# A change to a kernel

A Trainium2 kernel in raw Bass for eight cores. Each change is traced through the code before it is run; then its result is given, and at the end why.

## The inputs

From the reference program:

~~~python
D_MODEL = 1024
BATCH = 1
SEQ = 1024
DEPTH = 1
CTX_LEN = 256
GRID_W = 64
MLA_HEADS = 16
QK_NOPE = 64
QK_ROPE = 32
V_DIM = 64
Q_LORA = 256
KV_LORA = 128
ROPE_PAIRS = QK_ROPE // 4
ROPE_BASE = 10000.0
Q_BLOCK = 128
ATTN_SCALE = (QK_NOPE + QK_ROPE) ** -0.5
D_INNER = 2 * D_MODEL
SSM_HEAD_DIM = 64
SSM_HEADS = D_INNER // SSM_HEAD_DIM
SSM_GROUPS = 8
D_STATE = 128
D_CONV = 5
CHUNK = 128
CONV_DIM = D_INNER + 2 * SSM_GROUPS * D_STATE
D_FF = 4 * D_MODEL
N_MOD = 6
EPS = 1e-6
IN_SPLITS = (Q_LORA, KV_LORA, QK_ROPE, D_INNER, CONV_DIM, 2 * SSM_HEADS, D_MODEL, D_MODEL)
D_IN_PROJ = Q_LORA + KV_LORA + QK_ROPE + D_INNER + CONV_DIM + 2 * SSM_HEADS + 2 * D_MODEL
kernel_name = "hybrid_mla_ssd_dit_block"
~~~

The reference program's inputs, by name, type and shape, before any split over the cores:

~~~text
x: float32 [1, 1024, 1024]
c: float32 [1, 1024]
ctx: float32 [1, 256, 1024]
c_ctx: float32 [1024]
norm1_g: float32 [1, 1024]
norm2_g: float32 [1, 1024]
w_mod: float32 [1, 1024, 6144]
b_mod: float32 [1, 6144]
w_in: float32 [1, 1024, 8672]
q_a_g: float32 [1, 256]
w_uq: float32 [1, 256, 1536]
kv_a_g: float32 [1, 128]
w_ukv: float32 [1, 128, 2048]
qk_q_g: float32 [1, 96]
qk_k_g: float32 [1, 96]
conv_w: float32 [1, 5, 4096]
conv_b: float32 [1, 4096]
dt_bias: float32 [1, 2, 32]
a_log: float32 [1, 2, 32]
d_skip: float32 [1, 2, 32]
ssm_norm_g: float32 [1, 2048]
w_proj_a: float32 [1, 1024, 1024]
w_proj_b: float32 [1, 2048, 1024]
w_out: float32 [1, 1024, 1024]
w_mlp1: float32 [1, 1024, 4096]
w_mlp2: float32 [1, 4096, 1024]
~~~

## The kernel

This version passes the check below. Parts that the changes do not touch are left out, as marked.

~~~python
from contextlib import ExitStack
import numpy as np
import concourse.bass as bass
from concourse import mybir
F32 = mybir.dt.float32
F32R = mybir.dt.float32r
ALU = mybir.AluOpType
ACT = mybir.ActivationFunctionType
AX_X = mybir.AxisListType.X
CORES = 8
P = 128
D = 1024
KD = D // P
NLAT, NCTX = 1024, 256
NTOK = NLAT + NCTX
LT, CT = NLAT // P, NCTX // P
NT = LT + CT
OWN = CT
MIRRORED = CORES // 2
BACK_ONLY = tuple(range(OWN + 1, OWN + 1 + CORES // 2))
STATE_TILES = tuple(t for t in range(NT) if t != OWN)
HEADS, NOPE, ROPE, VD = 16, 64, 32, 64
QKD = NOPE + ROPE
PAIRS = HEADS // 2
QL, KVL = 256, 128
DI = 2 * D
SH, GROUPS, DS = 32, 8, 128
R = SH // GROUPS
HP = DI // SH
GC = DI // GROUPS
TAPS = 5
PAD = TAPS // 2
TPAD = P + 2 * PAD
FF = 4 * D
EPS = 1e-6
# ... lines 36 to 45 left out
ITEM = D
PARTS = ((0, 0), (1, 0), (0, 1))
K_IDENT, K_MASKS, K_EDGE, K_SCAN = 0, P, 5 * P, 5 * P + 2 * NT * PAD
K_ALL = K_SCAN + NT * 2
def bcast(ap, *shape):
    return ap.to_broadcast([ap.shape[0], *shape])
class Chain:
    def __init__(self, eng, sem):
        self.eng, self.sem, self.n = eng, sem, 0
# ... lines 55 to 58 left out
class Ctx:
    def __init__(self, nc, io):
        self.nc, self.io = nc, io
    def sb(self, st, name, shape, dt=F32, side="left"):
        return st.enter_context(self.nc.sbuf_tensor(name, shape, dt, side=side))
    def banks(self, st, name):
        return st.enter_context(self.nc.psum_tensor(name, [P, 8, 512], F32))
    def sem(self, name):
        return self.nc.alloc_semaphore(name=name)
def root(pool, step, out, squares, width, minus_half):
    step(pool.tensor_scalar(squares, squares, 1.0 / width, EPS, ALU.mult, ALU.add))
# ... lines 70 to 87 stand in the diff
    with ExitStack() as st:
        sb = lambda n, s, dt=F32: k.sb(st, n, s, dt)
        sem = lambda n: k.sem("n_" + n)
# ... lines 91 to 125 stand in the diff
        @block.tensor
        def _(pe):
            pe.wait_ge(acted, 1)
            def products(j):
                b, half = divmod(j, 2)
                if b >= 2 and half == 0:
# ... lines 132 to 263 stand in the diff
KV_W = KVL + ROPE
# ... lines 265 to 271 stand in the diff
JOB_GROUP = NT + 1
JOBS_PER_GROUP = 3 * len(SEGS) + 1
TURN_CUTS = ((0, 4), (4, 8), (8, NT))
SEG_ALL = TURN_ALL = (0, 1, 2)
STATE_FIRST = XW_RING
def item_of(g, what):
    return SMALL_ITEMS + CQ_ITEMS + GROUP_ITEMS * g + ("xs0", "xs1", "B", "z0", "z1").index(what)
def job_of(g, ct, seg=0):
    return JOB_GROUP + JOBS_PER_GROUP * g + len(SEGS) * ct + seg
def turn_numbers():
# ... lines 282 to 289 left out
    return {x: n for n, x in enumerate(order)}
TURN = turn_numbers()
def ssd_params(k, st):
    sb = lambda n, s: k.sb(st, n, s)
    return ([sb(n, [P, 2 * SH]) for n in ("bias", "nega")]
            + [sb("skip2", [P, 2, SH]), sb("conv", [P, GROUPS, 4, TAPS + 1]), sb("gains", [P, GROUPS, 2]), sb("gT", [P, 3]), sb("gr", [P, ROPE])])
def load_params(k, act, params, par_in):
    io = k.io
    bias, nega, skip2, conv, gains, gT, gr = params
    loads = [(dst, src.partition_broadcast(P)) for dst, src in (
# ... lines 300 to 306 stand in the diff
    ident = const[:, K_IDENT:K_IDENT + P]
    masks = const[:, K_MASKS:K_EDGE].rearrange("p (m n) -> p m n", m=4)
    edge = const[:, K_EDGE:K_SCAN].rearrange("p (s t x) -> p s t x", s=2, t=NT)
    scan = const[:, K_SCAN:K_ALL]
    N = NT * 2 * SH
# ... lines 312 to 320 stand in the diff
        ones = sb("ones", [P, P])
        skip = sb("skip", [P, SH])
        W = sb("W", [P, NT, 2, SH])
# ... lines 324 to 327 left out
        cv = sb("cv", [P, 2, NTOK])
# ... lines 329 to 335 left out
        t1 = sb("t1", [P, 2, GC])
# ... lines 337 to 341 left out
        ps = k.banks(st, "ps_ssd")
        v, m, e, l, u_t, dA = (tk[:].rearrange("p t n -> p (t n)")[:, j * N:(j + 1) * N] for j in range(6))
        cs = xw[:].rearrange("p s n -> p (s n)")[:, 0:NT * KV_W].rearrange("p (t n) -> p t n", t=NT)
        cq = xw[:].rearrange("p s n -> p (s n)")[:, NT * KV_W:NT * KV_W + QL]
        cvf = cv[:].rearrange("p a n -> p (a n)")
        ka, kb = (cvf[:, j * LT * ROPE:(j + 1) * LT * ROPE].rearrange("p (t x) -> p t x", t=LT) for j in range(2))
# ... lines 348 to 354 stand in the diff
        dve_ok, act_ok, dec_mm, tab_ok, rs_c, sc_ok, ones_ok = (
            sem(n) for n in ("dve_ok", "act_ok", "dec_mm", "tab_ok", "rs_c", "sc_ok", "ones_ok"))
        halo_ok, conv_ok, xb_ok = sem("halo_ok"), sem("conv_ok"), sem("xb_ok")
        xw_ok, st_mm, xd_ok, dtx_ok, sr_ok, h_ok = (sem(n) for n in ("xw_ok", "st_mm", "xd_ok", "dtx_ok", "sr_ok", "h_ok"))
# ... lines 359 to 362 left out
        h = (hH, hL)
        w = (wH, wL)
        def piece(i, k_rows):
            return [t[:, i % FRONT_SPLIT].rearrange("p (k n) -> p k n", k=k_rows) for t in w]
        def wait_piece_used(eng, i):
            if i == 0:
                eng.wait_ge(first_used, 1)
            elif i < SMALL_ITEMS:
                eng.wait_ge(ring_mm, NT)
            elif i < SMALL_ITEMS + CQ_ITEMS:
                eng.wait_ge(ring_mm, JOB_CQ + 1)
            else:
                g, j = divmod(i - SMALL_ITEMS - CQ_ITEMS, GROUP_ITEMS)
                if j < 3:
                    eng.wait_ge(ring_mm, job_of(g, j, len(SEGS) - 1) + 1)
# ... lines 378 to 382 left out
            return ap.rearrange("p (a q x) -> p a q x", a=R // 2, x=HP)[:, :, 0:4:3]
        def group_heads(tab, g):
            return tab[:, :, g * R:(g + 1) * R]
# ... lines 386 to 397 stand in the diff
                    load(item_of(g, what))
                if g >= 1:
                    sp.wait_ge(ring_mm, job_of(g - 1, 3) + 1)
                else:
                    norm.wait_left(sp)
                sp.dma_start(wc[:].rearrange("p k n -> p (k n)"), io["w_c"][g]).then_inc(wc_in, 16)
                for what in ("z0", "z1"):
                    load(item_of(g, what))
        @block.tensor
        def _(pe):
            def ring(n):
                if n >= 3:
                    if n - 3 < NT:
                        pe.wait_ge(dt_ev, n - 2)
                    else:
                        pe.wait_ge(ring_ev, n - 3 - NT + 1)
                return ps[:, n % 3]
# ... lines 415 to 419 left out
            def small_part(t, a, b, halves=range(2)):
                for half, kk in ((half, kk) for half in halves for kk in range(KD // 2)):
                    k_all = half * KD // 2 + kk
                    ins = pe.matmul(ps[:, t % 3, 0:SMALL_W], h[a][:, k_all, t * P:(t + 1) * P], piece(half, KD // 2)[b][:, kk],
# ... lines 424 to 449 stand in the diff
                    pe.wait_ge(lo_ok, SMALL_ITEMS + half + 1)
                    wp = piece(SMALL_ITEMS + half, KD // 2)
                    for kk in range(KD // 2):
                        k_all = half * KD // 2 + kk
                        for a, b in PARTS:
                            ins = pe.matmul(o[:, 0:QL], h[a][:, k_all, OWN * P:(OWN + 1) * P], wp[b][:, kk],
                                            start=k_all == 0 and (a, b) == PARTS[0], stop=k_all == KD - 1 and (a, b) == PARTS[-1])
                ins.then_inc(ring_mm, 1)
            def stream(g, ct, segs=SEG_ALL):
                i = item_of(g, ("xs0", "xs1", "B")[ct])
                pe.wait_ge(lo_ok, i + 1)
                wp = piece(i, KD)
                for seg in segs:
# ... lines 463 to 468 left out
                    ins.then_inc(ring_mm, 1)
            def c_own(g):
# ... lines 471 to 474 left out
                ins.then_inc(ring_mm, 1)
            def z_own(g):
# ... lines 477 to 479 left out
                for half, what in enumerate(("z0", "z1")):
                    i = item_of(g, what)
                    pe.wait_ge(lo_ok, i + 1)
                    wp = piece(i, KD // 2)
                    for kk in range(KD // 2):
                        k_all = half * KD // 2 + kk
# ... lines 486 to 498 left out
            def decays():
# ... lines 500 to 502 left out
                for d, (end, own) in enumerate(((SLOW, UP), (SUP, LOW))):
                    pe.matmul(ps[:, 6 + d, 0:NT * SH], masks[:, end], three(dA)[:, :, d], start=True, stop=False)
                    pe.matmul(ps[:, 6 + d, 0:NT * SH], ones[:], three(u_t)[:, :, d], start=False, stop=True)
                    pe.matmul(ps[:, 6 + d, NT * SH:(NT + 1) * SH], masks[:, own], three(dA)[:, OWN, d], start=True, stop=True).then_inc(dec_mm, 1)
            def turn_rows(g, ct, cuts=TURN_ALL):
                what = ("xs0", "xs1", "B")[ct]
                pe.wait_ge(xb_ok, 4 * g + ct + 1)
                row = cv[:, (3 * g + ct) % 2]
                for j in cuts:
                    t0, t1_ = TURN_CUTS[j]
                    o = turn_bank(what, g, j)
                    for t in range(t0, t1_):
                        ins = pe.transpose(o[:, (t - t0) * P:(t - t0 + 1) * P], row[:, t * P:(t + 1) * P], ident)
                    ins.then_inc(turn_mm, 1)
            def state(g, begin=0, end=len(STATE_TILES)):
                if g >= 1 and begin == 0:
                    pe.wait_ge(t1_ok, g)
                for n in range(begin, end):
# ... lines 521 to 525 left out
                    lo = GC if t in BACK_ONLY else 0
# ... lines 527 to 596 left out
        def _(act):
            step = Chain(act, chain_a)
            def hi(i):
                act.wait_ge(raw_in[i % FRONT_RAW], 16 * (i // FRONT_RAW + 1))
                if i >= FRONT_SPLIT:
                    wait_piece_used(act, i - FRONT_SPLIT)
                act.activation(wH[:, i % FRONT_SPLIT], raw[:, i % FRONT_RAW], ACT.Copy).then_inc(hi_ok, 1)
# ... lines 604 to 612 left out
            def c_in(g):
# ... lines 614 to 618 left out
            def state_out(g):
# ... lines 620 to 622 left out
                act.activation(H[:], ps[:, 6], ACT.Copy).then_inc(h_ok, 1)
            def silu(g, ct):
                act.wait_ge(conv_ok, 4 * g + ct + 1)
                row = cv[:, (3 * g + ct) % 2] if ct < 3 else cvC[:]
                act.activation(row, row, ACT.Silu).then_inc(xb_ok, 1)
            def turned(*job):
# ... lines 629 to 631 left out
            def rows_turned(g, ct, cuts=TURN_ALL):
# ... lines 633 to 639 left out
                for j in cuts:
                    t0, t1_ = TURN_CUTS[j]
                    o = turned(what, g, j)
                    act.activation(tk[:, t0:t1_, ct * P:(ct + 1) * P], o[:, 0:(t1_ - t0) * P].rearrange("p (t n) -> p t n", n=P),
                                   ACT.Copy).then_inc(turn_ev, 1)
# ... lines 645 to 650 left out
            def compressed_norm():
# ... lines 652 to 654 left out
                act.activation(ss[:, 2], ss[:, 1], ACT.Exp, scale=-0.5).then_inc(rs_c, 1)
# ... lines 656 to 678 left out
            def u_out(g):
                o = turned("u", g, 0)
                for c in range(2):
                    ins = act.activation(uT[:, 2 * g + c], o[:, c * P:(c + 1) * P], ACT.Copy, scale=gains[:, g, c:c + 1])
                ins.then_inc(turn_ev, 1)
            def z_in(g):
                act.wait_ge(z_mm, g + 1)
# ... lines 686 to 702 stand in the diff
            act.activation(nega[:], nega[:], ACT.Exp).then_inc(act_ok, 1)
            hi(3)
            hi(item_of(0, "xs0"))
# ... lines 706 to 708 left out
            act.activation(l, e, ACT.Ln, bias=1.0).then_inc(act_ok, 1)
            act.wait_ge(ring_mm, JOB_CQ + 1)
            act.activation(cq, ps[:, JOB_CQ % 3, 0:QL], ACT.Copy).then_inc(ring_ev, 1)
            act.wait_ge(ring_ev, 1)
            hi(item_of(0, "xs1"))
            hi(item_of(0, "B"))
# ... lines 715 to 761 left out
        def _(dve):
            step = Chain(dve, chain_v)
            four = lambda a: a.rearrange("p (c d h) -> p c d h", c=NT, d=2)
            def small_out(t):
                dve.wait_ge(ring_mm, t + 1)
                o = ps[:, t % 3]
                dve.tensor_copy(cs[:, t], o[:, 0:KV_W])
                dve.tensor_tensor(v[:, t * 2 * SH:(t + 1) * 2 * SH], o[:, KV_W:KV_W + 2 * SH], bias[:], ALU.add).then_inc(dt_ev, 1)
            def tables_first():
# ... lines 771 to 802 left out
                split(dve, DA[1][:], four(dA)[:, OWN], DA[0][:]).then_inc(dve_ok, 1)
            def compressed_scale():
# ... lines 805 to 811 left out
                halves = lambda a: a.rearrange("p t (x h y) -> p (t x) h y", x=2, h=2)
# ... lines 813 to 815 left out
            def tables_last():
# ... lines 817 to 819 left out
                dve.tensor_tensor(per_head(flat, 2 * NT), per_head(flat, 2 * NT), bcast(scan.unsqueeze(2), 2 * NT, SH), ALU.mult).then_inc(tab_ok, 1)
# ... lines 821 to 841 left out
            def own_masked(g):
                dve.wait_ge(cb_mm, g + 1)
                dve.tensor_tensor(cbm[:], bcast(ps[:, 3, GC:GC + P].unsqueeze(1), 2, P), masks[:, UP:LOW + 1], ALU.mult).then_inc(cbm_ok, 1)
            def own_coefficients(g):
# ... lines 846 to 853 left out
                for d in range(2):
                    ins = dve.tensor_tensor(per_head(t1[:, d]), per_head(ps[:, 6, d * GC:(d + 1) * GC]),
                                            bcast(EA[:, d, g * R:(g + 1) * R].unsqueeze(2), R, HP), ALU.mult)
                ins.then_inc(t1_ok, 1)
            def own_gated(g):
# ... lines 859 to 863 left out
                dve.tensor_tensor(quads(u[:]), y_cols(ps[:, 7]), quads(xd[:]), ALU.add).then_inc(y_read, 1)
                dve.wait_ge(y_read, g + 1)
                dve.wait_ge(z_ev, g + 1)
                dve.tensor_tensor(u[:], u[:], zs[:, g % 2], ALU.mult).then_inc(u_ok, 1)
# ... lines 868 to 910 stand in the diff
                convolve(g, 0)
                if g >= 1:
# ... lines 913 to 926 left out
        def _(pool):
            step = Chain(pool, chain_p)
            def lo(i):
                pool.wait_ge(hi_ok, i + 1)
                split(pool, wL[:, i % FRONT_SPLIT], raw[:, i % FRONT_RAW], wH[:, i % FRONT_SPLIT]).then_inc(lo_ok, 1)
            def halos(g, ct):
# ... lines 933 to 935 left out
                last, first, n = slice(P, P + PAD), slice(PAD, 2 * PAD), NT - 1
# ... lines 937 to 941 left out
                pool.tensor_tensor(pre[:, 0, PAD + P:], pre[:, 1, first], edge[:, 1, 0], ALU.mult).then_inc(halo_ok, 1)
            def halos_c(g):
                pool.wait_ge(ring_ev, job_of(g, 3) + 1 - NT)
                pool.tensor_tensor(preC[:, 0:PAD], preC[:, 0:PAD], edge[:, 0, OWN], ALU.mult)
                pool.tensor_tensor(preC[:, PAD + P:], preC[:, PAD + P:], edge[:, 1, OWN], ALU.mult).then_inc(halo_ok, 1)
# ... lines 947 to 959 left out
            def own_x(g):
                if g >= 1:
                    pool.wait_ge(y_mm, g)
                own = per_head(tk[:, OWN, 0:GC])
# ... lines 964 to 968 left out
                pool.tensor_tensor(per_head(xd[:]), own, bcast(skip[:, g * R:(g + 1) * R].unsqueeze(2), R, HP), ALU.mult).then_inc(xd_ok, 1)
            def masked(g):
                if g >= 1:
                    pool.wait_ge(seg_mm, g)
                for part in range(2):
                    for d in range(2):
                        ins = pool.tensor_tensor(per_head(sr[part][:, d]), bcast(DA[part][:, d, g * R:(g + 1) * R].unsqueeze(2), R, P),
                                                 bcast(masks[:, (UP, LOW)[d]].unsqueeze(1), R, P), ALU.mult)
                ins.then_inc(sr_ok, 1)
            def own_sum(g):
                pool.wait_ge(t1_ok, g + 1)
                pool.wait_ge(xd_ok, g + 1)
                step(pool.tensor_tensor(xd[:], xd[:], t1[:, 0], ALU.add))
                pool.tensor_tensor(xd[:], xd[:], t1[:, 1], ALU.add).then_inc(s2_ok, 1)
            def own_root(g):
# ... lines 984 to 996 stand in the diff
                    own_root(g - 2)
                if g >= 1:
# ... lines 999 to 1001 left out
                lo(item_of(g, "z0"))
# ... lines 1003 to 1005 left out
                lo(item_of(g, "z1"))
# ... lines 1007 to 1024 left out
        last.wait_own_x = wait_own_x
        last.wait_streams, last.wait_ring, last.wait_over = wait_streams, wait_ring, wait_over
# ... lines 1027 to 1029 left out
SCORE_CUTS = ((0, 4), (4, 8), (8, NT))
# ... lines 1031 to 1034 left out
PT_RING, V_RING, KN_RING = 3, 4, 2
# ... lines 1036 to 1061 left out
def attention(k, block, mixer, keep, cqT, ckvT, kr, attT, modrows, tail_raw, tail_in):
    nc, io = k.nc, k.io
    const, eps, act_c = keep["const"], keep["eps"], keep["act_c"]
    ident = const[:, K_IDENT:K_IDENT + P]
    with ExitStack() as st:
        sb = lambda n, s, dt=F32: k.sb(st, n, s, dt)
        sem = lambda n: k.sem("a_" + n)
# ... lines 1069 to 1088 left out
        ps = k.banks(st, "ps_a")
# ... lines 1090 to 1098 left out
        wkv_in, par_in, rows_in = sem("wkv_in"), sem("par_in"), sem("rows_in")
        wq_in = [sem(f"wq_in{j}") for j in range(QW // 512)]
        late_in = [sem(f"late_in{j}") for j in range(LATE_RING)]
        hi_ok, lo_p, lo_v = sem("hi_ok"), sem("lo_p"), sem("lo_v")
        job_mm, ev_a, ev_v = sem("job_mm"), sem("ev_a"), sem("ev_v")
# ... lines 1104 to 1143 left out
        def _(pe):
            def bank(*job):
# ... lines 1146 to 1156 left out
            def proj(p, j):
                o = bank("proj", p, j)
                for t in range(2):
                    c0 = (2 * j + t) * P
# ... lines 1161 to 1164 left out
            def q_turn(j):
                o = bank("qturn", j)
                for i in range(4):
                    c0 = (4 * j + i) * QKD
                    ins = pe.transpose(o[0:QKD, i * P:(i + 1) * P], qv[:, c0:c0 + QKD], ident)
                ins.then_inc(job_mm, 1)
            def turn(p, h, j):
# ... lines 1172 to 1174 left out
                t0, t1 = SCORE_CUTS[j]
# ... lines 1176 to 1267 left out
        def projected(eng, copy, p, j, sem_ev):
            o = taken(eng, "proj", p, j).rearrange("p (t n) -> p t n", t=2)
            tiles = slice(2 * j, 2 * j + 2)
# ... lines 1271 to 1584 left out
    done, counts = [], {"v": 0, "p": 0}
# ... lines 1586 to 1591 left out
def tail(k, block, mixer, att, keep, hown, uT, attT, modrows, raw_kept, raw_in):
    nc, io = k.nc, k.io
    const = keep["const"]
    ident = const[:, K_IDENT:K_IDENT + P]
    with ExitStack() as st:
        sb = lambda n, s, dt=F32: k.sb(st, n, s, dt)
        sem = lambda n: k.sem("e_" + n)
# ... lines 1599 to 1613 left out
        ps = k.banks(st, "ps_e")
        x_in, hi_ok, lo_v, lo_p, used = sem("x_in"), sem("hi_ok"), sem("lo_v"), sem("lo_p"), sem("used")
        st_hi, st_lo = sem("st_hi"), sem("st_lo")
        sig_ok, prod_a, mg_ok, turned, thi, tlo = (sem(n) for n in ("sig_ok", "prod_a", "mg_ok", "turned", "thi", "tlo"))
        x1_ok, sqr_ok, rs_ok, xn_ok = sem("x1_ok"), sem("sqr_ok"), sem("rs_ok"), sem("xn_ok")
# ... lines 1619 to 1630 left out
        def done(eng, *what):
# ... lines 1632 to 1796 left out
        def _(dve):
# ... lines 1798 to 1837 left out
            for half in range(HALVES):
# ... lines 1839 to 1842 left out
                dve.tensor_tensor(mg[:, cols], mg[:, cols], sig[:, 2 + half], ALU.add).then_inc(mg_ok, 1)
# ... lines 1844 to 1848 left out
            for half in range(HALVES):
# ... lines 1850 to 1853 left out
                dve.tensor_tensor(x1[:, cols], x1[:, cols], xo[:, cols], ALU.add).then_inc(x1_ok, 1)
# ... lines 1855 to 1859 left out
            for half in range(HALVES):
                cols = slice(half * 512, half * 512 + 512)
                dve.scalar_tensor_tensor(mg[:, cols], mg[:, cols], ss[:, 2:3], shift2[:, cols], ALU.mult, ALU.add).then_inc(xn_ok, 1)
            for half in range(HALVES):
                turned_lo(2 + half, h2[1][:, 4 * half:4 * half + 4], h2[0][:, 4 * half:4 * half + 4], half)
            def square(s):
                lo_before("w1", s, 3)
                dve.wait_ge(relu_ok, s + 1)
                if s >= 2:
                    dve.wait_ge(turned, 4 + s - 1)
                dve.tensor_tensor(hs[:, s % 2], rl[:, s % 2], rl[:, s % 2], ALU.mult).then_inc(hs_ok, 1)
# ... lines 1871 to 1879 left out
            for half in range(HALVES):
                cols = slice(half * 512, half * 512 + 512)
                step(dve.tensor_tensor(mg[:, cols], ps[:, 4 + half], gate2[:, cols], ALU.mult))
                dve.tensor_tensor(x1[:, cols], x1[:, cols], mg[:, cols], ALU.add).then_inc(out_ok, 1)
        @block.gpsimd
        def _(pool):
            step = Chain(pool, chain_p)
            norm_at = TAIL["wo", 1, 3] + NORM_AHEAD
            for n in range(len(TAIL)):
                if n == norm_at:
                    pool.wait_ge(sqr_ok, 2)
                    step(pool.tensor_tensor(ss[:, 0:1], ss[:, 0:1], ss[:, 1:2], ALU.add))
                    root(pool, step, ss[:, 2:3], ss[:, 0:1], D, keep["minus_half"]).then_inc(rs_ok, 1)
                if TAIL_LO[n][0] == "p":
                    split_lo(pool, n)
def build(nc, io):
    k = Ctx(nc, io)
    with ExitStack() as top:
        keep = {"const": k.sb(top, "const", [P, K_ALL]), "eps": k.sb(top, "eps", [P, 1]), "minus_half": k.sb(top, "minus_half", [P, 2 * NT]), "act_c": k.sb(top, "act_c", [P, KD, 2])}
        hown = k.sb(top, "hown", [P, KD, TPAD])
        cqT = k.sb(top, "cqT", [P, 2, P])
        ckvT = k.sb(top, "ckvT", [P, NTOK])
        kr = k.sb(top, "kr", [P, NT, ROPE])
        uT = k.sb(top, "uT", [P, 2 * GROUPS, P])
        params, params_in = ssd_params(k, top), k.sem("s_par_in")
# ... lines 1905 to 1912 stand in the diff
            tail_in = [k.sem(f"tail_in{j}") for j in range(TAIL_RAW)]
            att = attention(k, block, mixer, keep, cqT, ckvT, kr, attT, modrows, tail_raw, tail_in)
            tail(k, block, mixer, att, keep, hown, uT, attT, modrows, tail_raw, tail_in)
def _own_chunk(core):
    return core if core < MIRRORED else CORES - 1 - core
def _constants(core):
# ... lines 1919 to 1921 left out
    own = _own_chunk(core)
    chunk = [(own + j) % LT for j in range(LT)]
# ... lines 1924 to 1944 left out
def _pieces(a, k_rows, cols):
    rows, n = a.shape
# ... lines 1947 to 1976 left out
def _handed(x, mirrored):
# ... lines 1978 to 1982 left out
    front = [_pieces(small, KD // 2, SMALL_W), _pieces(w_in[:, 0:QL], KD // 2, QL)]
# ... lines 1984 to 1988 left out
    tiles = np.stack([np.stack([conv[2 * g], conv[2 * g + 1], conv[2 * GROUPS + g], conv[3 * GROUPS + g]], 0) for g in range(GROUPS)], 0)
# ... lines 1990 to 1995 left out
def _tokens(x, core):
    lat = x["x"][0][::-1] if core >= MIRRORED else x["x"][0]
    own = _own_chunk(core)
    return np.ascontiguousarray(np.roll(lat.reshape(LT, P, D), -own, 0).reshape(NLAT, D))
def program(inputs, nc):
# ... lines 2001 to 2003 left out
    io = {n[3:]: nc.dram_tensor(n, a.shape, F32, kind="ExternalInput").ap() for n, a in maps[0].items()}
    io["out"] = nc.dram_tensor("out_0", (P, D), F32, kind="ExternalOutput").ap()
    return maps, io
def kernel(**inputs):
# ... lines 2008 to 2010 left out
    maps, io = program(inputs, nc)
    build(nc, io)
    r = _run(nc, maps, core_ids=list(range(CORES)))
    rows = [r.results[core]["out_0"] for core in range(CORES)]
    rows = [a[::-1] if core >= MIRRORED else a for core, a in enumerate(rows)]
    return np.concatenate(rows, 0)[None]
~~~

## The check

Each version is built for the chip and then run in the instruction-level simulator with its race detector on. The run must end, and the outputs must be finite and agree with the reference within bounds. A version can fail by a data race, a semaphore race, a deadlock, NaN or inf, wrong values, a read of memory that it has not written, or a refusal by the build. The simulator fills memory that was never written with NaN and refuses most reads of bytes that still belong to an earlier tile.

## Change 1, to the kernel above

~~~diff
--- before.py
+++ after.py
@@ -70,18 +70,16 @@
     return pool.tensor_tensor(out, squares, minus_half[:, 0:out.shape[-1]], ALU.pow)
 def split(eng, lo, raw, hi):
     return eng.tensor_tensor(lo, raw, hi, ALU.subtract)
-X_RING, WM_RING = 7, 3
+X_RING, WM_RING, H_RING = 5, 3, 2
 MB = 4
 MOD_HALVES = 2 * MB
-RMS_GROUPS = tuple((t, min(t + 2, NT)) for t in range(0, NT - 4, 2)) + tuple((t, t + 1) for t in range(NT - 4, NT))
-LOADS = ("w", "x", "w", "w", "x", "w", "x", "w", "x", "w", "x", "w", "x", "w") + ("x",) * (NT - 6)
-TURNS_AFTER = {2: (0, 2), 4: (2, 4), 6: (4, 6), 7: (6, 8)}
-TURNS_LATE = range(8, NT)
+QUAD = 32
 RANGES = tuple((t, t + 2) for t in range(0, NT, 2))
-LO_POOL = 3
+TURN_BANK = 4
+LOADS = ("x", "x") + ("w",) * (MOD_HALVES - 1) + ("front", "front", "w") + ("x",) * (NT - 2)
 class Handed:
     pass
-def norm_in(k, block, keep, hH, hL, hown, load_more):
+def norm_in(k, block, keep, hH, hL, hown, load_more, raw, raw_in):
     nc, io, n_ = k.nc, k.io, Handed()
     const, eps, act_c = keep["const"], keep["eps"], keep["act_c"]
     ident = const[:, K_IDENT:K_IDENT + P]
@@ -91,35 +89,42 @@
         wm = sb("wm", [P, WM_RING, KD // 2, 512])
         junk = sb("junk", [P, D])
         xt = sb("xt", [P, X_RING, D])
-        hT = sb("hT", [P, KD, NTOK])
+        hT = sb("hT", [P, H_RING, KD, 2 * P])
         cT = sb("cT", [P, KD, 2])
+        act_w = sb("act_w", [P, KD, QUAD])
+        sel = sb("sel", [P, 2])
         bT = sb("bT", [P, 2 * KD])
         n1 = sb("n1", [P, KD])
-        mrow = sb("mrow", [2, 2, 512])
+        mrow = sb("mrow", [P, 2, 512])
         modT = sb("modT", [P, 2 * KD, 2])
         ss = sb("ss", [P, 2, NT])
         ps = k.banks(st, "ps_norm")
-        c_in, id_in, par_in, acted, eps_ok = sem("c_in"), sem("id_in"), sem("par_in"), sem("acted"), sem("eps_ok")
+        c_in, id_in, par_in, acted, set_ok = sem("c_in"), sem("id_in"), sem("par_in"), sem("acted"), sem("set_ok")
         wm_in = [sem(f"wm_in{j}") for j in range(WM_RING)]
         x_in = [sem(f"x_in{j}") for j in range(X_RING)]
-        mod_mm, row_ok, mod_turned = sem("mod_mm"), sem("row_ok"), sem("mod_turned")
+        mod_mm, row_ok, mod_turned, mod_ok = sem("mod_mm"), sem("row_ok"), sem("mod_turned"), sem("mod_ok")
         rs, xn_ok, turned, ev_a, ev_v = sem("rs"), sem("xn_ok"), sem("turned"), sem("ev_a"), sem("ev_v")
-        h_ok, hi_ok, lo_p, lo_v, own_ok = sem("h_ok"), sem("hi_ok"), sem("lo_p"), sem("lo_v"), sem("own_ok")
+        hi_ok, lo_v, own_ok, sel_ok = sem("hi_ok"), sem("lo_v"), sem("own_ok"), sem("sel_ok")
         chain_v, chain_p, sq_ok = sem("chain_v"), sem("chain_p"), sem("sq_ok")
         step_v = Chain(nc.vector, chain_v)
+        def turned_part(kt):
+            return ps[:, TURN_BANK + kt // 2, kt % 2 * 2 * P:(kt % 2 + 1) * 2 * P]
         @block.sync
         def _(sp):
             sp.dma_start(cT[:], io["cvec"]).then_inc(c_in, 16)
-            n_wm = t = 0
+            n_wm = t = n_front = 0
             for kind in LOADS:
                 if kind == "w":
                     if n_wm >= WM_RING:
                         sp.wait_ge(mod_mm, n_wm - WM_RING + 1)
                     sp.dma_start(wm[:, n_wm % WM_RING].rearrange("p k n -> p (k n)"), io["w_mod"][n_wm]).then_inc(wm_in[n_wm % WM_RING], 16)
                     n_wm += 1
+                elif kind == "front":
+                    sp.dma_start(raw[:, n_front], io["w_front"][n_front]).then_inc(raw_in[n_front], 16)
+                    n_front += 1
                 else:
                     if t >= X_RING:
-                        sp.wait_ge(turned, 2 * (t - X_RING) + 2)
+                        sp.wait_ge(turned, KD // 2 * ((t - X_RING) // 2 + 1))
                     src = io["ctx"][t * P:(t + 1) * P] if t < CT else io["x"][(t - CT) * P:(t - CT + 1) * P]
                     sp.dma_start(xt[:, t % X_RING], src).then_inc(x_in[t % X_RING], 16)
                     t += 1
@@ -132,132 +137,135 @@
                     pe.wait_ge(row_ok, b - 1)
                 pe.wait_ge(wm_in[j % WM_RING], 16 * (j // WM_RING + 1))
                 for kk in range(KD // 2):
-                    k_all = half * KD // 2 + kk
-                    mm = pe.matmul(ps[0:2, b % 2], act_c[:, k_all], wm[:, j % WM_RING, kk], start=k_all == 0, stop=k_all == KD - 1)
+                    mm = pe.matmul(ps[QUAD * kk:QUAD * (kk + 1), b % 2], act_w[:, half * KD // 2 + kk], wm[:, j % WM_RING, kk], start=half == 0, stop=half == 1)
                 mm.then_inc(mod_mm, 1)
-            def turn_tile(t):
-                pe.wait_ge(xn_ok, t + 1)
-                if t >= 2:
-                    pe.wait_ge(ev_a, t - 1)
-                    pe.wait_ge(ev_v, t - 1)
-                for h in range(2):
-                    for j in range(4):
-                        ins = pe.transpose(ps[:, 4 + 2 * (t % 2) + h, j * P:(j + 1) * P],
-                                           xt[:, t % X_RING, (4 * h + j) * P:(4 * h + j + 1) * P], ident)
-                    ins.then_inc(turned, 1)
+            def turn_pair(r):
+                pe.wait_ge(xn_ok, 2 * r + 2)
+                if r >= 1:
+                    pe.wait_ge(ev_a, r)
+                    pe.wait_ge(ev_v, r)
+                for kt in range(KD):
+                    for j, t in enumerate(range(*RANGES[r])):
+                        ins = pe.transpose(turned_part(kt)[:, j * P:(j + 1) * P], xt[:, t % X_RING, kt * P:(kt + 1) * P], ident)
+                    if kt % 2:
+                        ins.then_inc(turned, 1)
             def turn_rows(b):
                 pe.wait_ge(row_ok, b + 1)
+                if b == 0:
+                    pe.wait_ge(sel_ok, 1)
                 for c in range(4):
                     j = 4 * b + c
-                    ins = pe.transpose(ps[:, 2, 2 * j:2 * j + 2], mrow[0:2, b % 2, c * P:(c + 1) * P], ident[0:2, 0:2])
+                    ins = pe.matmul(ps[:, 2, 2 * j:2 * j + 2], mrow[:, b % 2, c * P:(c + 1) * P], sel[:], start=True, stop=True)
                 ins.then_inc(mod_turned, 1)
             for j in range(MOD_HALVES):
                 products(j)
-                if j == 1:
+                if j == 2:
                     pe.wait_ge(id_in, 16)
-                for t in range(*TURNS_AFTER.get(j, (0, 0))):
-                    turn_tile(t)
-                    if (j, t) == (MOD_HALVES - 1, 6):
-                        turn_rows(MB - 1)
+                    turn_pair(0)
                 if j >= 2 and j % 2 == 0:
                     turn_rows(j // 2 - 1)
-            n_.turn_tile = turn_tile
+            turn_rows(MB - 1)
+            n_.turn_pair = turn_pair
         @block.scalar
         def _(act):
             act.dma_start(const[:], io["const"]).then_inc(id_in, 16)
             for dst, src in ((bT[:], io["b_modT"]), (n1[:], io["norm1"])):
                 act.dma_start(dst, src).then_inc(par_in, 16)
             act.wait_ge(c_in, 16)
-            act.activation(act_c[:], cT[:], ACT.Silu).then_inc(acted, 1)
-            load_more(act)
+            act.wait_ge(set_ok, 1)
+            act.activation(act_w[:, :, 0:2], cT[:], ACT.Silu).then_inc(acted, 1)
+            act.activation(act_c[:], cT[:], ACT.Silu)
             def square(t):
                 act.wait_ge(x_in[t % X_RING], 16 * (t // X_RING + 1))
                 act.activation(junk[:], xt[:, t % X_RING], ACT.Square, accum_out=ss[:, 0, t:t + 1]).then_inc(sq_ok, 1)
                 act.wait_ge(sq_ok, t + 1)
-            def evac(t):
-                act.wait_ge(turned, 2 * t + 2)
-                act.activation(hT[:, 4:8, t * P:(t + 1) * P], ps[:, 4 + 2 * (t % 2) + 1].rearrange("p (j n) -> p j n", j=4), ACT.Copy).then_inc(ev_a, 1)
-            for t in range(0, 6, 2):
-                square(t)
-                square(t + 1)
-                evac(t)
-                evac(t + 1)
-            for t in range(6, NT - 1):
-                square(t)
-            evac(6)
-            square(NT - 1)
-            evac(7)
-            n_.evac_a = evac
+            square(0)
+            square(1)
+            load_more(act)
+            n_.square = square
         @block.vector
         def _(dve):
-            dve.memset(eps[:], EPS).then_inc(eps_ok, 1)
-            def evac(t):
-                dve.wait_ge(turned, 2 * t + 1)
-                dve.tensor_copy(hT[:, 0:4, t * P:(t + 1) * P], ps[:, 4 + 2 * (t % 2)].rearrange("p (j n) -> p j n", j=4)).then_inc(ev_v, 1)
+            dve.memset(act_w[:], 0.0).then_inc(set_ok, 1)
+            dve.memset(eps[:], EPS)
+            dve.wait_ge(id_in, 16)
+            dve.tensor_reduce(sel[:], ident.rearrange("p (j s) -> p s j", j=P // QUAD)[:, 0:2], AX_X, ALU.add).then_inc(sel_ok, 1)
             def row_out(b):
                 dve.wait_ge(mod_mm, 2 * b + 2)
                 if b >= 2:
                     dve.wait_ge(mod_turned, b - 1)
-                dve.tensor_copy(mrow[:, b % 2], ps[0:2, b % 2]).then_inc(row_ok, 1)
+                dve.tensor_copy(mrow[:, b % 2], ps[:, b % 2]).then_inc(row_ok, 1)
             def scale(t):
-                dve.wait_ge(rs, [a <= t < b for a, b in RMS_GROUPS].index(True) + 1)
+                dve.wait_ge(rs, t // 2 + 1)
                 dve.tensor_scalar(xt[:, t % X_RING], xt[:, t % X_RING], ss[:, 1, t:t + 1], None, ALU.mult).then_inc(xn_ok, 1)
-            for t in range(0, 6, 2):
-                scale(t)
-                scale(t + 1)
-                row_out(t // 2)
-                evac(t)
-                evac(t + 1)
-            scale(6)
-            scale(7)
-            row_out(MB - 1)
-            evac(6)
+            scale(0)
+            scale(1)
+            for b in range(MB):
+                row_out(b)
             dve.wait_ge(mod_turned, MB)
             dve.wait_ge(par_in, 32)
-            raw = ps[:, 2, 0:4 * KD].rearrange("p (c s) -> p c s", s=2)
-            step_v(dve.tensor_tensor(modT[:], raw, bcast(bT[:].unsqueeze(2), 2 * KD, 2), ALU.add))
+            raw_mod = ps[:, 2, 0:4 * KD].rearrange("p (c s) -> p c s", s=2)
+            step_v(dve.tensor_tensor(modT[:], raw_mod, bcast(bT[:].unsqueeze(2), 2 * KD, 2), ALU.add))
             s = modT[:, KD:]
             step_v(dve.tensor_scalar(s, s, 1.0, None, ALU.add))
-            step_v(dve.tensor_tensor(s, s, bcast(n1[:].unsqueeze(2), KD, 2), ALU.mult))
-            n_.evac_v, n_.scale = evac, scale
+            dve.tensor_tensor(s, s, bcast(n1[:].unsqueeze(2), KD, 2), ALU.mult).then_inc(mod_ok, 1)
+            n_.scale = scale
         @block.gpsimd
         def _(pool):
             step = Chain(pool, chain_p)
             step(pool.memset(keep["minus_half"][:], -0.5))
-            for a, b in RMS_GROUPS:
+            def root_pair(r):
+                a, b = RANGES[r]
                 pool.wait_ge(sq_ok, b)
                 root(pool, step, ss[:, 1, a:b], ss[:, 0, a:b], D, keep["minus_half"]).then_inc(rs, 1)
+            root_pair(0)
+            n_.root_pair = root_pair
         def columns(r):
             return slice(RANGES[r][0] * P, RANGES[r][1] * P)
-        def modulate(dve, r):
-            dve.wait_ge(ev_a, RANGES[r][1])
-            dve.wait_ge(ev_v, RANGES[r][1])
-            which = 1 if r == 0 else 0
-            for kt in range(KD):
-                ins = dve.tensor_scalar(hT[:, kt, columns(r)], hT[:, kt, columns(r)], modT[:, KD + kt, which:which + 1],
-                                        modT[:, kt, which:which + 1], ALU.mult, ALU.add)
-            ins.then_inc(h_ok, 1)
+        def which(r):
+            return 1 if r == 0 else 0
+        def evac_a(act, r):
+            act.wait_ge(mod_ok, 1)
+            if r >= H_RING:
+                act.wait_ge(lo_v, r - H_RING + 1)
+            s = which(r)
+            for bank in (0, 2):
+                act.wait_ge(turned, KD // 2 * r + bank + 1)
+                for kt in (2 * bank, 2 * bank + 1):
+                    ins = act.activation(hT[:, r % H_RING, kt], turned_part(kt), ACT.Identity, scale=modT[:, KD + kt, s:s + 1], bias=modT[:, kt, s:s + 1])
+            ins.then_inc(ev_a, 1)
+        def evac_v(dve, r):
+            dve.wait_ge(mod_ok, 1)
+            if r >= H_RING:
+                dve.wait_ge(hi_ok, r - H_RING + 1)
+            s = which(r)
+            for bank in (1, 3):
+                dve.wait_ge(turned, KD // 2 * r + bank + 1)
+                for kt in (2 * bank, 2 * bank + 1):
+                    ins = dve.tensor_scalar(hT[:, r % H_RING, kt], turned_part(kt), modT[:, KD + kt, s:s + 1], modT[:, kt, s:s + 1], ALU.mult, ALU.add)
+            ins.then_inc(ev_v, 1)
         def rounded(act, r):
-            act.wait_ge(h_ok, r + 1)
-            act.activation(hH[:, :, columns(r)], hT[:, :, columns(r)], ACT.Copy).then_inc(hi_ok, 1)
-        def left(eng, r, rows, done):
-            eng.wait_ge(hi_ok, r + 1)
-            split(eng, hL[:, rows, columns(r)], hT[:, rows, columns(r)], hH[:, rows, columns(r)]).then_inc(done, 1)
-        def own_columns(act):
-            act.activation(hown[:, :, PAD:PAD + P], hT[:, :, OWN * P:(OWN + 1) * P], ACT.Copy)
-            act.activation(hown[:, :, 0:PAD], hT[:, :, NTOK - PAD:NTOK], ACT.Copy)
-            act.activation(hown[:, :, PAD + P:], hT[:, :, (OWN + 1) * P:(OWN + 1) * P + PAD], ACT.Copy).then_inc(own_ok, 1)
+            act.wait_ge(ev_a, r + 1)
+            act.wait_ge(ev_v, r + 1)
+            own, after, before = OWN // 2, (OWN + 1) // 2, len(RANGES) - 1
+            h = hT[:, r % H_RING]
+            if r == own:
+                act.activation(hown[:, :, PAD:PAD + P], h[:, :, OWN % 2 * P:(OWN % 2 + 1) * P], ACT.Copy).then_inc(own_ok, 1)
+            if r == after:
+                c0 = (OWN + 1) % 2 * P
+                act.activation(hown[:, :, PAD + P:], h[:, :, c0:c0 + PAD], ACT.Copy).then_inc(own_ok, 1)
+            if r == before:
+                act.activation(hown[:, :, 0:PAD], h[:, :, 2 * P - PAD:], ACT.Copy).then_inc(own_ok, 1)
+            act.activation(hH[:, :, columns(r)], h, ACT.Copy).then_inc(hi_ok, 1)
+        def left(dve, r):
+            dve.wait_ge(hi_ok, r + 1)
+            split(dve, hL[:, :, columns(r)], hT[:, r % H_RING], hH[:, :, columns(r)]).then_inc(lo_v, 1)
         def wait_split(eng, r):
-            eng.wait_ge(lo_p, r + 1)
             eng.wait_ge(lo_v, r + 1)
         def wait_left(eng):
             wait_split(eng, len(RANGES) - 1)
-            eng.wait_ge(own_ok, 1)
+            eng.wait_ge(own_ok, 3)
         n_.wait_rounded = lambda eng, r: eng.wait_ge(hi_ok, r + 1)
-        n_.modulate, n_.rounded, n_.own_columns, n_.wait_split, n_.wait_left = modulate, rounded, own_columns, wait_split, wait_left
-        n_.left_v = lambda dve, r: left(dve, r, slice(LO_POOL, KD), lo_v)
-        n_.left_p = lambda pool, r: left(pool, r, slice(0, LO_POOL), lo_p)
-        n_.mod_mm, n_.turned = mod_mm, turned
+        n_.evac_a, n_.evac_v, n_.rounded, n_.left, n_.wait_split, n_.wait_left = evac_a, evac_v, rounded, left, wait_split, wait_left
         return n_
 SMALL_PARTS = ((0, 0), (0, 1), (1, 0))
 SMALL_W = 256
@@ -265,7 +273,6 @@
 SMALL_ITEMS, CQ_ITEMS, GROUP_ITEMS = 2, 2, 5
 FRONT_ITEMS = SMALL_ITEMS + CQ_ITEMS + GROUPS * GROUP_ITEMS
 FRONT_RAW, FRONT_SPLIT = 2, 3
-LO_EARLY = (1, 3, 4)
 SEGS = ((NCTX, 512), (NCTX + 512, 512), (0, NCTX))
 XW_RING = 4
 JOB_CQ = NT
@@ -300,7 +307,7 @@
         (bias[:], io["dt_bias"]), (nega[:], io["a_log"]), (skip2[:].rearrange("p d h -> p (d h)"), io["d_skip"]), (gr[:], io["k_rope_gain"]))]
     for dst, src in loads + [(conv[:], io["conv"]), (gains[:], io["ssm_gain"]), (gT[:], io["c_gain"])]:
         act.dma_start(dst, src).then_inc(par_in, 16)
-def ssd(k, block, norm, params, par_in, keep, hH, hL, hown, cqT, ckvT, kr, uT):
+def ssd(k, block, norm, params, par_in, keep, hH, hL, hown, cqT, ckvT, kr, uT, raw, raw_in, wH, wL):
     nc, io, last = k.nc, k.io, Handed()
     const, eps = keep["const"], keep["eps"]
     bias, nega, skip2, conv, gains, gT, gr = params
@@ -312,9 +319,6 @@
     with ExitStack() as st:
         sb = lambda n, s, dt=F32: k.sb(st, n, s, dt)
         sem = lambda n: k.sem("s_" + n)
-        raw = sb("raw_s", [P, FRONT_RAW, ITEM])
-        wH = sb("wsH", [P, FRONT_SPLIT, ITEM], F32R)
-        wL = sb("wsL", [P, FRONT_SPLIT, ITEM], F32R)
         xw = sb("xw", [P, XW_RING, 2 * GC])
         tk = sb("tk", [P, NT, GC + DS])
         wc = sb("wc", [P, KD, P])
@@ -348,7 +352,6 @@
         rope = cvf[:, 2 * LT * ROPE:4 * LT * ROPE].rearrange("p (a t x) -> p a t x", a=2, t=LT)
         E = EC[:, 0]
         junk = t1[:, 0]
-        raw_in = [sem(f"raw_in{j}") for j in range(FRONT_RAW)]
         wc_in, rope_in, hi_ok, lo_ok, first_used = sem("wc_in"), sem("rope_in"), sem("hi_ok"), sem("lo_ok"), sem("first_used")
         ring_mm, ring_ev, dt_ev = sem("ring_mm"), sem("ring_ev"), sem("dt_ev")
         turn_mm, turn_ev = sem("turn_mm"), sem("turn_ev")
@@ -386,12 +389,9 @@
         @block.sync
         def _(sp):
             def load(i):
-                if i >= FRONT_RAW:
-                    sp.wait_ge(lo_ok, max(2, i - FRONT_RAW + 1))
-                else:
-                    sp.wait_ge(norm.mod_mm, MOD_HALVES - 1)
+                sp.wait_ge(lo_ok, i - FRONT_RAW + 1)
                 sp.dma_start(raw[:, i % FRONT_RAW], io["w_front"][i]).then_inc(raw_in[i % FRONT_RAW], 16)
-            for i in range(SMALL_ITEMS + CQ_ITEMS):
+            for i in range(FRONT_RAW, SMALL_ITEMS + CQ_ITEMS):
                 load(i)
             for g in range(GROUPS):
                 for what in ("xs0", "xs1", "B"):
@@ -424,26 +424,28 @@
                                     start=k_all == 0 and (a, b) == SMALL_PARTS[0], stop=k_all == KD - 1 and (a, b) == SMALL_PARTS[-1])
                 return ins
             def small():
-                norm.wait_rounded(pe, 0)
-                for a, b in SMALL_PARTS[:2]:
-                    pe.wait_ge(lo_ok if b else hi_ok, SMALL_ITEMS)
-                    for t in range(*RANGES[0]):
-                        small_part(t, a, b)
-                norm.wait_split(pe, 0)
-                for t in range(*RANGES[0]):
-                    small_part(t, *SMALL_PARTS[2]).then_inc(ring_mm, 1)
-                for t in TURNS_LATE:
-                    norm.turn_tile(t)
-                for r, tiles in enumerate(RANGES[1:], 1):
+                last = len(RANGES) - 1
+                for r, (t0, t1) in enumerate(RANGES):
+                    norm.wait_rounded(pe, r)
+                    if r == 0:
+                        pe.wait_ge(lo_ok, SMALL_ITEMS)
+                    for t in (t0, t1 - 1):
+                        ring(t)
+                        if r < last or t == t0:
+                            for a, b in SMALL_PARTS[:2]:
+                                small_part(t, a, b)
+                        if t == t0 and r < last:
+                            norm.turn_pair(r + 1)
                     norm.wait_split(pe, r)
-                    for t in range(*tiles):
-                        ring(t)
-                        for halves in (((0, 1),) if t < NT - 1 else ((0,), (1,))):
+                    if r < last:
+                        for t in (t0, t1 - 1):
+                            small_part(t, *SMALL_PARTS[2]).then_inc(ring_mm, 1)
+                    else:
+                        small_part(t0, *SMALL_PARTS[2]).then_inc(ring_mm, 1)
+                        for halves in ((0,), (1,)):
                             for a, b in SMALL_PARTS:
-                                ins = small_part(t, a, b, halves)
-                            if halves == (0,):
-                                ins.then_inc(first_used, 1)
-                        ins.then_inc(ring_mm, 1)
+                                ins = small_part(t1 - 1, a, b, halves)
+                            ins.then_inc(first_used if halves == (0,) else ring_mm, 1)
             def cq_own():
                 o = ring(JOB_CQ)
                 for half in range(2):
@@ -686,17 +688,18 @@
                 if g >= 2:
                     act.wait_ge(u_ok, g - 1)
                 act.activation(zs[:, g % 2], ps[:, 3, 0:GC], ACT.Silu).then_inc(z_ev, 1)
-            act.wait_ge(norm.mod_mm, MOD_HALVES)
             hi(0)
             hi(1)
-            for n in range(3):
-                norm.rounded(act, n)
-            for t in TURNS_LATE:
-                norm.evac_a(t)
-            norm.rounded(act, 3)
-            hi(2)
-            norm.rounded(act, 4)
-            norm.own_columns(act)
+            norm.square(2)
+            norm.square(3)
+            for r in range(len(RANGES)):
+                norm.evac_a(act, r)
+                norm.rounded(act, r)
+                if r + 2 < len(RANGES):
+                    for t in range(*RANGES[r + 2]):
+                        norm.square(t)
+                if r == 2:
+                    hi(2)
             norm.wait_left(act)
             act.dma_start(rope, io["rope"]).then_inc(rope_in, 16)
             act.wait_ge(par_in, 16 * len(params))
@@ -868,43 +871,22 @@
             def own_scaled(g):
                 dve.wait_ge(rs_ok, g + 1)
                 dve.tensor_scalar(u[:], u[:], ssu[:, 1:2], None, ALU.mult).then_inc(un_ok, 1)
-            def lo(i):
-                dve.wait_ge(hi_ok, i + 1)
-                dve.wait_ge(lo_ok, i)
-                split(dve, wL[:, i % FRONT_SPLIT], raw[:, i % FRONT_RAW], wH[:, i % FRONT_SPLIT]).then_inc(lo_ok, 1)
-            norm.modulate(dve, 0)
-            norm.modulate(dve, 1)
-            norm.left_v(dve, 0)
-            lo(LO_EARLY[0])
-            norm.left_v(dve, 1)
-            norm.evac_v(7)
-            for t in TURNS_LATE:
-                norm.scale(t)
             dve.wait_ge(par_in, 16 * len(params))
-            norm.modulate(dve, 2)
-            dve.wait_ge(norm.turned, 2 * NT)
-            for t in range(0, 2):
-                small_out(t)
-            norm.modulate(dve, 3)
-            norm.left_v(dve, 2)
-            for t in range(2, 4):
-                small_out(t)
-            norm.left_v(dve, 3)
-            for t in TURNS_LATE:
-                norm.evac_v(t)
-            norm.modulate(dve, 4)
-            for t in range(4, 6):
-                small_out(t)
-            norm.left_v(dve, 4)
-            for t in range(6, NT):
-                if t == NT - 1:
-                    lo(LO_EARLY[1])
+            for r in range(len(RANGES)):
+                norm.evac_v(dve, r)
+                if r + 1 < len(RANGES):
+                    for t in range(*RANGES[r + 1]):
+                        norm.scale(t)
+                if r >= 1:
+                    for t in range(*RANGES[r - 1]):
+                        small_out(t)
+                norm.left(dve, r)
+            for t in range(*RANGES[-1]):
                 small_out(t)
             norm.wait_left(dve)
             dve.memset(ones[:], 1.0).then_inc(ones_ok, 1)
             dve.memset(pre[:, 0, 0:PAD], 0.0)
             dve.memset(pre[:, 1, PAD + P:], 0.0).then_inc(pads, 1)
-            lo(LO_EARLY[2])
             tables_first()
             compressed_scale()
             for g in range(GROUPS):
@@ -984,13 +966,10 @@
                 pool.wait_ge(usq_ok, g + 1)
                 root(pool, step, ssu[:, 1:2], ssu[:, 0:1], GC, keep["minus_half"]).then_inc(rs_ok, 1)
             lo(0)
-            for n in range(len(RANGES)):
-                norm.left_p(pool, n)
-                if n == 3:
-                    pool.wait_ge(lo_ok, 2)
-                    lo(2)
-            pool.wait_ge(lo_ok, LO_EARLY[-1] + 1)
-            for i in range(LO_EARLY[-1] + 1, SMALL_ITEMS + CQ_ITEMS + 3):
+            lo(1)
+            for r in range(1, len(RANGES)):
+                norm.root_pair(r)
+            for i in range(SMALL_ITEMS, SMALL_ITEMS + CQ_ITEMS + 3):
                 lo(i)
             for g in range(GROUPS):
                 if g >= 2:
@@ -1905,8 +1884,11 @@
         with nc.Block() as block:
             with ExitStack() as st:
                 hH, hL = (k.sb(st, n, [P, KD, NTOK], F32R) for n in ("hTH", "hTL"))
-                norm = norm_in(k, block, keep, hH, hL, hown, lambda act: load_params(k, act, params, params_in))
-                mixer = ssd(k, block, norm, params, params_in, keep, hH, hL, hown, cqT, ckvT, kr, uT)
+                raw = k.sb(st, "raw_s", [P, FRONT_RAW, ITEM])
+                raw_in = [k.sem(f"s_raw_in{j}") for j in range(FRONT_RAW)]
+                wH, wL = (k.sb(st, n, [P, FRONT_SPLIT, ITEM], F32R) for n in ("wsH", "wsL"))
+                norm = norm_in(k, block, keep, hH, hL, hown, lambda act: load_params(k, act, params, params_in), raw, raw_in)
+                mixer = ssd(k, block, norm, params, params_in, keep, hH, hL, hown, cqT, ckvT, kr, uT, raw, raw_in, wH, wL)
             attT = k.sb(top, "attT", [P, PAIRS, P], side="right")
             modrows = k.sb(top, "modrows", [P, LATE, 512], side="right")
             tail_raw = k.sb(top, "tail_raw", [P, RAW_KEPT, ITEM], side="right")
~~~

### Trace

1. Hunks in order.
 - Constants: `X_RING` 7→5, new `H_RING = 2`, `QUAD`, `TURN_BANK = 4`, new `LOADS`.
 - Norm tiles and semaphores: `hT` becomes a ring, `act_w`, `sel`, `mrow` [P,2,512]; `set_ok`, `mod_ok`, `sel_ok` added; `h_ok`, `lo_p`, `eps_ok` gone.
 - SP: "front" loads into `raw`; new x wait on `turned`.
 - PE: quadrant products in banks 0/1, `turn_pair` in banks 4-7, `turn_rows` as matmuls into bank 2.
 - ACT, DVE, Pool of norm: squares, scales, roots; evacuation now applies the modulation.
 - `rounded`, `left`, the own columns, the waits.
 - ssd: `raw`, `wH`, `wL` moved to `build`; SP load waits; `small()`; ACT, DVE and Pool opening sequences.

2. Products. `act_w[:, k]` is [128,32]. The DVE memset raises `set_ok`, ACT waits for it and writes columns 0:2, then raises `acted`, which PE waits on. The output is partitions 32kk..32kk+31 of bank b%2. For b=0, half 0 starts four quadrants with k=0..3 and half 1 adds k=4..7. Does a `start` clear a neighbour's partial sum? The Trainium skill's PSUM page makes the zero region bank × written quadrants, so each quadrant clears only itself. Start partitions 0/32/64/96 are its permitted column positions. All 128 partitions are written before `row_out` copies them.

3. `sel`: ident viewed as [P, s, j], s in 0:2, summed over j, is 1 where p%32 == s. The matmul of mrow[128,128] with sel[128,2] adds the four quadrants and transposes, giving [128,2]. PE waits `sel_ok` at b=0; DVE waits `id_in` first. Each bank 2 matmul is a complete group, so clearing bits loses no sum. `mrow` reuse: `row_out(2)` waits `mod_turned` 1 and `row_out(3)` waits 2. Banks: products b=2 wait `row_ok` 1, b=3 wait 2.

4. `act_c` is now written by an activation with no increment. Is its later reader ordered? `square(0)` follows on ACT and raises `sq_ok`; ScalarE is strict FIFO and later ACT increments feed every following phase. `eps` is likewise followed by the incrementing `sel` reduce.

5. x ring. t=5 (slot 0, tile 0) and t=6 wait turned 4; t=7 and 8 replace tiles 2 and 3 and wait 8; t=9 replaces tile 4 and waits 12. A pair gives four increments (kt 1,3,5,7), so 12 means pair 2 is out. Squares and scales of those tiles precede `xn_ok`. Loads 5 to 9 are issued before ssd's load(2).

6. Startup cycle? SP's eighth w waits mod_mm 5. PE reaches product 4 after `turn_pair(0)` (xn_ok 2, from squares 0 and 1 and root 0, supplied by x tiles loaded first) and `turn_rows(0)` (row_ok 1, on mod_mm 2). Front loads need no wait. ACT then runs hi(0), hi(1), squares 2 and 3; Pool runs lo(0), lo(1), root 1. This closes.

7. Main loop. r=0: both evacuations wait `mod_ok`, ACT rounds after ev_a 1 and ev_v 1, DVE scales 2 and 3, then left(0). PE runs the first parts of tile 0, turns pair 1 (xn_ok 4, ev 1), then tile 1, then after lo_v 1 raises ring_mm 1 and 2.
 r=2: evac_a waits lo_v 1, evac_v waits hi_ok 1; both mean slot 0's other-engine readers finished. DVE scales 6 and 7 using squares from ACT's r=1, then small_out 2 and 3 on ring_mm 4, already given by PE's r=1. PE ring(5) needs dt_ev 3, which DVE gives before left(2).
 r=4: ring(8) needs dt_ev 6 (DVE's r=3), ring(9) needs 7 (DVE's r=4, before left(4)). Tile 9 is then done in halves, raising `first_used` and ring_mm 10. No cycle.

8. Bank sharing in turns: kt 0,1 in bank 4, 2,3 in 5, 4,5 in 6, 6,7 in 7. ACT waits 4r+1 and 4r+3 for banks 4 and 6; DVE waits 4r+2 and 4r+4 for 5 and 7. Each wait means both halves of that bank are written. PE re-enters only after both evacuations of the previous pair. Bank 2 goes to tile 2 only after rounded(1), which follows `mod_ok`, hence the DVE read.

9. Same-engine read-after-write: ACT waits ev_a before rounding; left waits hi_ok, which covers ev_v; modT readers wait `mod_ok`; the chain covers modT's earlier steps. The removed `modulate` leaves no reader of `h_ok`.

10. Own columns: OWN=2 is pair 1, columns 0:128; the following tile 3 starts at 128 of the same pair; the last PAD columns are 254:256 of pair 4. Increments total 3, the value waited for.

11. Overlaid memory, in floats past the moved tiles: wm 0-6144, junk to 7168, xt to 12288, hT to 16384. ssd's xw is 0-2048 and tk 2048-5888. `small_out` writes cs and v early: do these hit a live tile? Both lie in wm, whose DMAs and matmuls precede ring_mm 1. wc, ones and pre are written after `wait_left`, which implies every ACT square, PE turn and DVE left. `raw`, `wH` and `wL` sit after hH/hL, the addresses they had before, so later overlays keep their place.

12. Space: top 6,132 floats, hH/hL 20,480, raw/wH/wL 8,192, norm tiles 17,758 (6144+1024+5120+4096+16+256+2+16+8+1024+32+20). That is 52,562 floats, 210,248 bytes, against about 208 KiB. The norm tiles fit by about 2,500 bytes, which small padding does not consume.

13. Front ring: load(2) waits lo_ok 1, load(3) waits 2. hi(2) uses split slot 2, never used before; hi(3) waits `first_used`. Pool alone now makes lo 0..6, so `lo_ok` has one ordered producer. hi(2) on ACT follows square(9), whose tile needs only turned 12, already met.

14. Legality: ACT Identity with pointer scale and bias reads PSUM and writes SBUF; DVE tensor_scalar has one PSUM input and two fp32 pointers. Pool touches only SBUF.

15. No fault follows. The riskiest access is the reuse of an hT slot two pairs later, closed against the other engine's readers by `act.wait_ge(lo_v, r - H_RING + 1)` and `dve.wait_ge(hi_ok, r - H_RING + 1)`. The remaining doubt is the narrow space margin and the left-out lines. The forecast is a pass.

Verdict before the run: it passes the check (chance of passing: 83 in 100).

### Result

The version passed the check. It also gave the right result on a Trainium2 chip.

## Why change 1 passed

A near version failed with a data race:

~~~text
RaceCondition: Single-core race (core 0)
READ(bias) without proper synchronization with prior op WRITE(bias) that updates s_par_in to 16, but this READ only waited on s_par_in >= 0. The prior op is SDMA packets on HWDGE queue of Activation (qActDynamicHW) engines 0,1,2,3,4,5,6,7,8,9,10,11,12,13,14,15 (#3 on engine 0).
Prior Instruction I-182 : ACT DMACopy wait:S[n_sq_ok]>=2 out=[dt.float32@bias_set:[[64, 128], [1, 64]]] in=[dt.float32@in_dt_bias_set:[[0, 128], [1, 64]]] queue=qActDynamicHW mode=Copy oob_is_err=True cce_op=AluOpType.bypass single_packet=False ant_dge_precooked=True  update:S[s_par_in]+=16
[cut]
~~~

From that version to this one:

~~~diff
--- before.py
+++ after.py
@@ -872,4 +872,5 @@
                 dve.wait_ge(rs_ok, g + 1)
                 dve.tensor_scalar(u[:], u[:], ssu[:, 1:2], None, ALU.mult).then_inc(un_ok, 1)
+            dve.wait_ge(par_in, 16 * len(params))
             for r in range(len(RANGES)):
                 norm.evac_v(dve, r)
@@ -883,5 +884,4 @@
             for t in range(*RANGES[-1]):
                 small_out(t)
-            dve.wait_ge(par_in, 16 * len(params))
             norm.wait_left(dve)
             dve.memset(ones[:], 1.0).then_inc(ones_ok, 1)
~~~

The easiest place to break was the DVE opening of `ssd`. `small_out(t)` computes `o[:, KV_W:KV_W + 2 * SH]` plus `bias[:]`, and `bias` is filled by a DMA that `load_params` issues on the ACT queue. The change rewrote the surrounding sequence and moved `load_more(act)` behind `square(0)` and `square(1)`.

`dve.wait_ge(par_in, 16 * len(params))` stands ahead of the new loop. It asks for 16 × 7 = 112, one 16 for each of the seven loads, so every parameter has landed before `small_out(0)` at r = 1.

The near version held the same wait after the loop and after the last `small_out(t)`. Its message reports a read of `bias` that had waited only on `s_par_in >= 0`, against I-182, the ACT DMACopy issued behind `S[n_sq_ok]>=2`. The message does not print the reading instruction; it is likely the first `small_out`. The deciding rule comes from the message and is backed by the Trainium skill's DMA page: data has landed only once the completion count has arrived. The matmul result that `small_out` waits for on `ring_mm` says nothing about `par_in`.

The `hT` ring is kept right by the cross-engine waits on `lo_v` and `hi_ok`.

The trace in hindsight. The forecast was right. Steps 5 to 8 and 11 to 13 carried it: x ring, startup order, bank hand-over, overlays, space and front ring; their counts hold when recounted, among them turned 4, 8 and 12, and 52,562 floats.

The gap: steps 7 and 11 follow `small_out` through `ring_mm` and its destinations but never ask who fills `bias` or name the `par_in` wait. Step 15 names the `hT` slot as the riskiest access, while the near run broke on `bias`. Step 4 rests on left-out lines for the later reader of `act_c`. The result settles the doubts over the space margin and the left-out lines.

To carry over. When a change reorders an engine's opening sequence or delays parameter loads, check for each moved call every DMA-filled operand, and that the full completion wait stands before its first read, apart from the wait for its matmul input.
